# A change to a kernel

A Trainium2 kernel in Tile. Each change is traced through the code before it is run; then its result is given, and at the end why.

## The inputs

From the reference program:

~~~python
D_MODEL = 2048
BATCH = 1
SEQ = 256
DEPTH = 2
N_A_LAYERS = DEPTH // 2
N_B_LAYERS = DEPTH - N_A_LAYERS
RMS_EPS = 1e-6
ROPE_BASE = 10000.0
RET_HEADS = 8
RET_QK_DIM = D_MODEL // RET_HEADS
RET_V_DIM = 2 * D_MODEL // RET_HEADS
RET_CHUNK = 128
MLA_HEADS = D_MODEL // 128
MLA_NOPE_DIM = 128
MLA_ROPE_DIM = 64
MLA_V_DIM = 128
MLA_KV_RANK = 512
MLA_Q_RANK = 3 * MLA_KV_RANK
ATTN_BLOCK = 128
D_FF = 4 * D_MODEL
kernel_name = "yoco_retention_mla_hybrid"
_drawn_inputs = setup_inputs
def setup_inputs(seed: int = 0) -> dict:
    key = jax.random.key(seed)
    ks = jax.random.split(key, 24)
    f32 = jnp.float32
    out_gain = (2.0 * DEPTH) ** -0.5
    def w(k, shape, fan_in, gain=1.0):
        return jax.random.normal(k, shape, f32) * (gain * fan_in ** -0.5)
    def g(k, shape):
        return 1.0 + 0.02 * jax.random.normal(k, shape, f32)
    nA, nB = N_A_LAYERS, N_B_LAYERS
    ret_in_width = 2 * RET_HEADS * RET_QK_DIM + 2 * RET_HEADS * RET_V_DIM
    x = jax.random.normal(ks[0], (BATCH, SEQ, D_MODEL), f32)
    offset = jax.random.randint(ks[1], (BATCH, 1), 0, 1024, dtype=jnp.int32)
    positions = offset + jnp.arange(SEQ, dtype=jnp.int32)[None, :]
    return {
        "x": x,
        "positions": positions,
        "norm_mix": g(ks[2], (DEPTH, D_MODEL)),
        "norm_mlp": g(ks[3], (DEPTH, D_MODEL)),
        "ret_w_in": w(ks[4], (nA, D_MODEL, ret_in_width), D_MODEL),
        "ret_w_out": w(ks[5], (nA, RET_HEADS * RET_V_DIM, D_MODEL), RET_HEADS * RET_V_DIM, out_gain),
        "kv_norm_in": g(ks[6], (D_MODEL,)),
        "mla_w_kv_down": w(ks[7], (D_MODEL, MLA_KV_RANK + MLA_ROPE_DIM), D_MODEL),
        "mla_kv_norm": g(ks[8], (MLA_KV_RANK,)),
        "mla_w_kv_up": w(ks[9], (MLA_KV_RANK, MLA_HEADS * (MLA_NOPE_DIM + MLA_V_DIM)), MLA_KV_RANK),
        "mla_k_nope_norm": g(ks[10], (MLA_NOPE_DIM,)),
        "mla_k_pe_norm": g(ks[11], (MLA_ROPE_DIM,)),
        "mla_w_dq": w(ks[12], (nB, D_MODEL, MLA_Q_RANK), D_MODEL),
        "mla_q_norm": g(ks[13], (nB, MLA_Q_RANK)),
        "mla_w_uq": w(ks[14], (nB, MLA_Q_RANK, MLA_HEADS * (MLA_NOPE_DIM + MLA_ROPE_DIM)), MLA_Q_RANK),
        "mla_q_nope_norm": g(ks[15], (nB, MLA_NOPE_DIM)),
        "mla_q_pe_norm": g(ks[16], (nB, MLA_ROPE_DIM)),
        "mla_w_o": w(ks[17], (nB, MLA_HEADS * MLA_V_DIM, D_MODEL), MLA_HEADS * MLA_V_DIM, out_gain),
        "mlp_w1": w(ks[18], (DEPTH, D_MODEL, D_FF), D_MODEL),
        "mlp_w2": w(ks[19], (DEPTH, D_FF, D_MODEL), D_FF, out_gain),
    }
def setup_inputs(seed=0):
    import zlib
    import numpy as np
    out = dict(_drawn_inputs(seed))
    spreads = {}
    factors = {'norm_mix': 4.4,
     'norm_mlp': 3.551,
     'kv_norm_in': 8.0,
     'mla_kv_norm': 8.0,
     'mla_k_nope_norm': 8.0,
     'mla_k_pe_norm': 8.0,
     'mla_q_norm': 8.0,
     'mla_q_nope_norm': 8.0,
     'mla_q_pe_norm': 8.0}
    for name, (base, spread) in spreads.items():
        noise = np.random.default_rng([zlib.crc32(name.encode()), seed]).standard_normal(out[name].shape)
        drawn = base * np.exp(spread * noise) if base else spread * noise
        out[name] = jnp.asarray(drawn.astype(out[name].dtype))
    for name, factor in factors.items():
        out[name] = (out[name] * factor).astype(out[name].dtype)
    return out
~~~

## The kernel

This version passes the check below.

~~~python
import math
from contextlib import ExitStack
import numpy as np
import concourse.bass as bass
import concourse.tile as tile
from concourse import mybir
from concourse._compat import with_exitstack
F32 = mybir.dt.float32
F32R = mybir.dt.float32r
BF16 = mybir.dt.bfloat16
I32 = mybir.dt.int32
AF = mybir.ActivationFunctionType
ALU = mybir.AluOpType
AX = mybir.AxisListType
PSUM = bass.MemoryType.PSUM
P = 128
NT = 2
S = NT * P
D = 2048
KD = D // P
NB = 4
FF = 4 * D
EPS = 1e-6
RH, RDK, RDV = 8, 256, 512
MH, NOPE, ROPE, MV, KVR, QR = 16, 128, 64, 128, 512, 1536
KV_NBS, Q_NB = (320, 256), 384
GROUPS = (6, 5, 5)
PI = math.pi
G_MIX0, G_MLP0, G_KV, G_MIX1, G_MLP1 = 0, 16, 32, 48, 64
G_CKV, G_CQ, G_KN, G_QN, G_ALL = 80, 84, 96, 97, 98
C_INVR, C_INVM, C_MASK, C_ID, C_ALL = 0, 128, 160, 544, 672
MAGIC = 1.5 * 2.0**23
MAGIC_HI = 1.5 * 2.0**35
def _pi_parts():
    two_pi = 2 * PI
    c1 = round(two_pi * 2**9) / 2**9
    c2 = round((two_pi - c1) * 2**23) / 2**23
    return c1, c2, two_pi - c1 - c2
@with_exitstack
def yoco(ctx: ExitStack, tc: tile.TileContext, a):
    nc = tc.nc
    pool = ctx.enter_context(tc.tile_pool(name="sb", bufs=1))
    psum = ctx.enter_context(tc.tile_pool(name="ps", bufs=1, space=PSUM))
    def f2k(shape, name, dtype=F32):
        return pool.tile([P, *shape], dtype, tag="f2k", bufs=14, name=name)
    def small(w, name):
        return pool.tile([P, w], F32, tag="small", bufs=40, name=name)
    def shaped(t, shape):
        v = t[:, : math.prod(shape)]
        return v.rearrange("p (a b) -> p a b", a=shape[0]) if len(shape) == 2 else v
    def bank(tag, shape, name):
        t = psum.tile([P, 512], F32, tag=tag, bufs=4 if tag == "acc" else 2, name=name)
        return shaped(t, shape)
    def two_banks(name):
        return psum.tile([P, 2, 512], F32, tag="at", bufs=1, name=name)
    def act_tile(name, dtype=F32R):
        return pool.tile([P, 2, 2, S], dtype, tag="act", bufs=20, name=name)
    queue = []
    clock = [0]
    def later(n, fn):
        queue.append((clock[0] + n, len(queue), fn))
    def run_first():
        i = min(range(len(queue)), key=lambda i: queue[i][:2])
        due, _, fn = queue.pop(i)
        fn()
    def tick():
        clock[0] += 1
        while queue and min(q[0] for q in queue) <= clock[0]:
            run_first()
    def need(items, n):
        while len(items) < n:
            run_first()
    gains = pool.tile([P, G_ALL], F32, name="gains")
    cst = pool.tile([P, C_ALL], F32, name="cst")
    pos_i = pool.tile([P, NT], I32, name="pos_i")
    gpe = pool.tile([P, 2 * ROPE], F32, name="gpe")
    nc.scalar.dma_start(gains, a["gains"])
    ident = cst[:, C_ID : C_ID + P]
    mask = cst[:, C_MASK : C_MASK + 3 * P]
    neg_half = pool.tile([P, 16], F32, name="neg_half")
    nc.gpsimd.memset(neg_half, -0.5)
    warm = small(1, "warm")
    nc.scalar.copy(warm, neg_half[:, 0:1])
    x = [[pool.tile([P, 512], F32, name=f"x_{t}_{b}") for b in range(NB)] for t in range(NT)]
    def gain(col):
        return gains[:, col : col + 1]
    def rstd(total, n, w, name):
        m = small(w, f"{name}_m")
        nc.gpsimd.tensor_scalar(m, total, 1.0 / n, EPS, op0=ALU.mult, op1=ALU.add)
        r = small(w, f"{name}_r")
        nc.gpsimd.tensor_tensor(r, m, neg_half[:, :w], op=ALU.pow)
        return r
    def square_sum(src, acc, name):
        junk = pool.tile([P, 512], BF16, tag="junk", bufs=2, name=f"{name}_sq")
        nc.scalar.activation(junk[:, : src.free_size()], src, AF.Square, accum_out=acc)
    def split(h, l, src, scale=None):
        if scale is None:
            nc.scalar.copy(h, src)
            nc.vector.tensor_tensor(l, src, h.bitcast(F32), op=ALU.subtract)
        else:
            nc.scalar.activation(h, src, AF.Copy, scale=scale)
            nc.vector.scalar_tensor_tensor(
                l, src, scale, h.bitcast(F32), op0=ALU.mult, op1=ALU.subtract
            )
    def split_act(v, src, scales=(None, None)):
        if scales == (None, None):
            split(v[:, :, 0], v[:, :, 1], src)
        else:
            for j in range(2):
                split(v[:, j, 0], v[:, j, 1], src[:, j], scales[j])
    def transposed(srcs, name):
        tp = bank("tp", [2, S], name)
        for j in range(2):
            for t in range(NT):
                nc.tensor.transpose(tp[:, j, t * P : (t + 1) * P], srcs(t, j), ident)
        return tp
    def stream(w, chunk, cols, name, use, done=None, before=None):
        raw = pool.tile([P, 2048], F32, tag="raw", bufs=3, name=f"{name}_raw")
        if before is None:
            nc.sync.dma_start(raw[:, :cols], w[chunk])
        n = cols // 2
        for half in range(2):
            src = raw[:, half * n : (half + 1) * n]
            if before is not None:
                nc.sync.dma_start(src, w[chunk][:, half * n : (half + 1) * n])
                before(half)
            wh = pool.tile([P, 1024], F32R, tag="wh", bufs=5, name=f"{name}_wh{half}")
            wl = pool.tile([P, 1024], F32R, tag="wl", bufs=5, name=f"{name}_wl{half}")
            split(wh[:, :n], wl[:, :n], src)
            use(half, wh, wl)
        if done is not None:
            queue.append((clock[0] + 1, -1, done))
        tick()
    def piece(w, chunk, acc, act, g, nk, nb, name, before=None, done=None):
        if before is None:
            need(act, 2 * g + 2)
        def use(half, wh, wl):
            for j in range(2):
                k = g * 4 + half * 2 + j
                rh, rl = (v[:, j * nb : (j + 1) * nb] for v in (wh, wl))
                for t in range(NT):
                    ah, al = (act[k // 2][:, j, i, t * P : (t + 1) * P] for i in range(2))
                    nc.tensor.matmul(acc[t], ah, rh, start=k == 0, stop=False)
                    nc.tensor.matmul(acc[t], ah, rl, start=False, stop=False)
                    nc.tensor.matmul(acc[t], al, rh, start=False, stop=k == nk - 1)
        stream(
            w, chunk, 4 * nb, f"{name}{g}", use, done and (lambda: done(acc)),
            before and (lambda half: before(2 * g + half)),
        )
    def gemm_t(w, chunk0, act, nk, name, done):
        acc = accs(512, name)
        n = nk // 8
        for g in range(n):
            need(act, 4 * g + 4)
            def use(half, wh, wl):
                for j in range(4):
                    k = g * 8 + half * 4 + j
                    a = act[k // 2][:, k % 2]
                    for f in range(2):
                        cols = slice(j * 256 + f * P, j * 256 + (f + 1) * P)
                        def low():
                            nc.tensor.matmul(acc[f][:, 0:S], wl[:, cols], a[:, 0], start=False, stop=False)
                        if k > 0:
                            low()
                        nc.tensor.matmul(
                            acc[f], wh[:, cols], a.rearrange("p i s -> p (i s)"), start=k == 0, stop=k == nk - 1
                        )
                        if k == 0:
                            low()
            stream(w, chunk0 + g, 2048, f"{name}{g}", use, (lambda: done(acc)) if g == n - 1 else None)
    def accs(nb, name):
        return [bank("acc", [nb], f"{name}_acc{t}") for t in range(NT)]
    def gemm(w, chunk0, act, nk, nb, name, done, before=None):
        acc = accs(nb, name)
        n = nk // 4
        for g in range(n - 1):
            piece(w, chunk0 + g, acc, act, g, nk, nb, name, before)
        last_piece(w, chunk0, acc, act, nk, nb, name, done, before)
    def last_piece(w, chunk0, acc, act, nk, nb, name, done, before=None):
        g = nk // 4 - 1
        piece(w, chunk0 + g, acc, act, g, nk, nb, name, before, done)
    def gemm_blocks(w, chunk_of, act, nk, name, done):
        n = nk // 4
        first = [accs(512, f"{name}{b}") for b in range(2)]
        for b in range(2):
            for g in range(n - 1):
                piece(w, chunk_of(b) + g, first[b], act, g, nk, 512, f"{name}{b}")
        for b in range(2):
            last_piece(w, chunk_of(b), first[b], act, nk, 512, f"{name}{b}", lambda acc, b=b: done(b, acc))
        for b in range(2, NB):
            gemm(w, chunk_of(b), act, nk, 512, f"{name}{b}", lambda acc, b=b: done(b, acc))
    def x_block_t(b, g0s, outs, name):
        for k2 in range(2):
            tp = transposed(
                lambda t, j: x[t][b][:, (2 * k2 + j) * P : (2 * k2 + j + 1) * P], f"{name}_tp{b}{k2}"
            )
            for g0, out in zip(g0s, outs):
                v = act_tile(f"{name}{g0}_{b}{k2}")
                split_act(v, tp, [gain(g0 + b * 4 + k2 * 2 + j) for j in range(2)])
                out.append(v)
    def x_rstd(ss, name):
        r = []
        for t in range(NT):
            tot = small(1, f"{name}_tot{t}")
            nc.vector.reduce_sum(tot, ss[t], axis=AX.X)
            r.append(rstd(tot, D, 1, f"{name}{t}"))
        return r
    def add_to_x(acc, b, ss, name, scales=None):
        for t in range(NT):
            if scales is None:
                nc.vector.tensor_tensor(x[t][b], acc[t], x[t][b], op=ALU.add)
            else:
                nc.vector.scalar_tensor_tensor(x[t][b], acc[t], scales[t], x[t][b], op0=ALU.mult, op1=ALU.add)
            if ss is not None:
                square_sum(x[t][b], ss[t][:, b : b + 1], f"{name}_{t}{b}")
    def into_next(ss, g0s, outs, r, name):
        def done(b, acc, scales=None):
            add_to_x(acc, b, ss, name, scales)
            later(1, lambda: x_block_t(b, g0s, outs, name))
            if b == NB - 1:
                r.extend(x_rstd(ss, name))
        return done
    c1, c2, c3 = _pi_parts()
    pos_f = pool.tile([P, NT], F32, name="pos_f")
    def sincos(inv, w, name):
        n = NT * w
        ang = f2k([NT, w], f"{name}_ang")
        for t in range(NT):
            nc.vector.tensor_scalar(ang[:, t], inv, pos_f[:, t : t + 1], None, op0=ALU.mult)
        flat = ang.rearrange("p t w -> p (t w)")
        k = f2k([2, n], f"{name}_k")
        for i in range(2):
            nc.vector.tensor_scalar(k[:, i], flat, 1 / (2 * PI), 0.25 * i, op0=ALU.mult, op1=ALU.add)
        nc.vector.tensor_scalar(k, k, MAGIC, -MAGIC, op0=ALU.add, op1=ALU.add)
        kh = f2k([2, n], f"{name}_kh")
        nc.vector.tensor_scalar(kh, k, MAGIC_HI, -MAGIC_HI, op0=ALU.add, op1=ALU.add)
        kl = f2k([2, n], f"{name}_kl")
        nc.vector.tensor_tensor(kl, k, kh, op=ALU.subtract)
        r = f2k([2, n], f"{name}_rr")
        both = flat.unsqueeze(1).to_broadcast([P, 2, n])
        nc.vector.scalar_tensor_tensor(r, kh, -c1, both, op0=ALU.mult, op1=ALU.add)
        for kk, c in ((kl, c1), (kh, c2), (kl, c2), (k, c3)):
            nc.vector.scalar_tensor_tensor(r, kk, -c, r, op0=ALU.mult, op1=ALU.add)
        nc.vector.tensor_scalar(r[:, 1], r[:, 1], PI / 2, None, op0=ALU.add)
        nc.vector.tensor_scalar(k, r, 1 / (2 * PI), MAGIC, op0=ALU.mult, op1=ALU.add)
        nc.vector.tensor_scalar(k, k, -MAGIC, None, op0=ALU.add)
        for c in (c1, c2 + c3):
            nc.vector.scalar_tensor_tensor(r, k, -c, r, op0=ALU.mult, op1=ALU.add)
        lim = 3.1415925
        nc.vector.tensor_scalar(r, r, lim, -lim, op0=ALU.min, op1=ALU.max)
        sc = f2k([2, NT, w], f"{name}_sc")
        nc.scalar.activation(sc.rearrange("p i t w -> p i (t w)"), r, AF.Sin)
        return sc
    scale = (NOPE + ROPE) ** -0.5
    rope_tab = pool.tile([P, 2, S], F32, name="rope_tab")
    pe_tabs = [[pool.tile([P, 2, ROPE], F32, name=f"petab{t}{i}") for i in range(2)] for t in range(NT)]
    gqn = pool.tile([P, 1], F32, name="gqn")
    def mla_tables():
        sm = sincos(cst[:, C_INVM : C_INVM + 32], 32, "tm")
        for t in range(NT):
            for i, s in ((0, 1.0), (1, scale)):
                tab = pe_tabs[t][i]
                g = gpe[:, i * ROPE : (i + 1) * ROPE]
                for half in range(2):
                    cols = slice(half * 32, half * 32 + 32)
                    other = slice(32 - half * 32, 64 - half * 32)
                    nc.vector.scalar_tensor_tensor(
                        tab[:, 0, cols], sm[:, 1, t], s, g[:, cols], op0=ALU.mult, op1=ALU.mult
                    )
                    nc.vector.scalar_tensor_tensor(
                        tab[:, 1, cols], sm[:, 0, t], s * (2 * half - 1), g[:, other], op0=ALU.mult, op1=ALU.mult
                    )
    def ret_tables():
        nc.vector.tensor_copy(pos_f, pos_i)
        ret_sc.append(sincos(cst[:, C_INVR : C_INVR + 128], 128, "tr"))
    def scale_tables():
        r0.extend(x_rstd(ss0, "n0"))
        (sc,) = ret_sc
        scaled = f2k([2, NT, P], "tr_scaled")
        for t in range(NT):
            nc.vector.tensor_scalar(scaled[:, :, t], sc[:, :, t], r0[t], None, op0=ALU.mult)
        def turn():
            nc.scalar.copy(rope_tab, transposed(lambda t, j: scaled[:, j, t], "tr_tp"))
        later(1, turn)
    act0, r0, y_act, ret_sc = [], [], [], []
    def first_inputs(c):
        t = f2k([2, S], f"x0t_{c}")
        nc.sync.dma_start(t, a["xt"][:, 2 * c : 2 * c + 2, :])
        v = act_tile(f"a0_{c}")
        split_act(v, t, [gain(G_MIX0 + 2 * c + j) for j in range(2)])
        act0.append(v)
    ss0 = [small(NB, f"ss0_{t}") for t in range(NT)]
    def load_x(b):
        for t in range(NT):
            nc.sync.dma_start(x[t][b], a["x"][t * P : (t + 1) * P, b * 512 : (b + 1) * 512])
            square_sum(x[t][b], ss0[t][:, b : b + 1], f"n0_{t}{b}")
    def start(half):
        first_inputs(half)
        if half == 3:
            nc.sync.dma_start(pos_i, a["pos"])
            nc.sync.dma_start(cst, a["cst"])
            nc.sync.dma_start(gpe, a["gpe"])
        if half == 7:
            later(1, ret_tables)
            later(2, lambda: (load_x(0), load_x(1)))
            later(3, lambda: (load_x(2), load_x(3), scale_tables()))
            later(12, mla_tables)
    def ret_rope(acc, out, name, wait):
        u = f2k([2, S], f"{name}_u")
        for i in range(2):
            nc.scalar.copy(u[:, i], acc[i][:, S:])
            nc.vector.tensor_tensor(u[:, i], acc[i][:, 0:S], u[:, i], op=ALU.add)
        def rotate():
            q = f2k([2, S], f"{name}_q")
            v = f2k([2, S], f"{name}_v")
            cos = rope_tab[:, 1].unsqueeze(1).to_broadcast([P, 2, S])
            nc.vector.tensor_tensor(q, u, cos, op=ALU.mult)
            for i in range(2):
                nc.vector.tensor_tensor(v[:, i], u[:, 1 - i], rope_tab[:, 0], op=ALU.mult)
            nc.vector.tensor_tensor(q[:, 0], q[:, 0], v[:, 0], op=ALU.subtract)
            nc.vector.tensor_tensor(q[:, 1], q[:, 1], v[:, 1], op=ALU.add)
            out.append(q)
        later(wait, rotate)
    def ret_scores(h, qk, out):
        dec = f2k([S], f"dec{h}")
        nc.sync.dma_start(dec, a["decay"][h])
        def go():
            q, k = qk
            sc = bank("tp", [3 * P], f"sc{h}")
            for m in range(NT):
                dst = sc[:, m * S : m * S + S - m * P]
                for j in range(2):
                    nc.tensor.matmul(dst, k[:, j, m * P : (m + 1) * P], q[:, j, m * P : S], start=j == 0, stop=j == 1)
            st = f2k([3 * P], f"st{h}")
            nc.vector.tensor_tensor(st[:, 0:S], sc[:, 0:S], dec, op=ALU.mult)
            nc.vector.tensor_tensor(st[:, S:], sc[:, S:], dec[:, 0:P], op=ALU.mult)
            sh = f2k([3 * P], f"sh{h}", F32R)
            sl = f2k([3 * P], f"sl{h}", F32R)
            split(sh, sl, st)
            out.extend((sh, sl))
        return go
    def ret_out(h, s, v, gate):
        o = two_banks(f"o{h}")
        ys = []
        for t in range(NT):
            for m in range(t + 1):
                lo = m * S + (t - m) * P
                sh, sl = (i[:, lo : lo + P] for i in s)
                vh, vl = v[m]
                nc.tensor.matmul(o[:, t], sh, vh, start=m == 0, stop=False)
                nc.tensor.matmul(o[:, t], sh, vl, start=False, stop=False)
                nc.tensor.matmul(o[:, t], sl, vh, start=False, stop=m == t)
        for t in range(NT):
            so = small(1, f"so{h}{t}")
            square_sum(o[:, t], so, f"o{h}{t}")
            ro = rstd(so, RDV, 1, f"o{h}{t}")
            y = f2k([512], f"y{h}{t}")
            nc.vector.scalar_tensor_tensor(y, o[:, t], ro, gate[t], op0=ALU.mult, op1=ALU.mult)
            ys.append(y)
        def turn():
            for k2 in range(2):
                tp = transposed(lambda t, j: ys[t][:, (2 * k2 + j) * P : (2 * k2 + j + 1) * P], f"ytp{h}{k2}")
                yt = act_tile(f"y{h}{k2}")
                split_act(yt, tp)
                y_act.append(yt)
        later(2, turn)
    for h in range(RH):
        qk, gate, v, s = [], [], [], []
        wait = 5 if h == 0 else 0
        def gated(acc, h=h, gate=gate, wait=wait):
            src = acc
            if wait:
                src = [f2k([512], f"gate_raw{t}") for t in range(NT)]
                for t in range(NT):
                    nc.scalar.copy(src[t], acc[t])
            def silu():
                for t in range(NT):
                    g = f2k([512], f"gate{h}{t}")
                    nc.scalar.activation(g, src[t], AF.Silu, scale=r0[t])
                    gate.append(g)
            later(wait, silu)
        def valued(acc, h=h, v=v, s=s, gate=gate):
            for t in range(NT):
                vh = f2k([512], f"vh{h}{t}", F32R)
                vl = f2k([512], f"vl{h}{t}", F32R)
                split(vh, vl, acc[t], r0[t])
                v.append((vh, vl))
            later(1, lambda: ret_out(h, s, v, gate))
        def keyed(acc, h=h, qk=qk, s=s, wait=wait):
            ret_rope(acc, qk, f"rk{h}", max(wait - 4, 0))
            later(max(wait - 4, 0) + 1, ret_scores(h, qk, s))
        gemm(a["ret_w_gv"], h * 4, act0, KD, 512, f"rg{h}", gated, None if h else start)
        gemm_t(
            a["ret_w_qk"], h * 2, act0, KD, f"rq{h}",
            lambda acc, h=h, qk=qk, wait=wait: ret_rope(acc, qk, f"rq{h}", max(wait - 2, 0)),
        )
        gemm_t(a["ret_w_qk"], (RH + h) * 2, act0, KD, f"rk{h}", keyed)
        gemm(a["ret_w_gv"], (RH + h) * 4, act0, KD, 512, f"rv{h}", valued)
    ss = [small(NB, f"ss1_{t}") for t in range(NT)]
    act, r = [], []
    gemm_blocks(
        a["ret_w_out"], lambda b: b * 8, y_act, 32, "ro", into_next(ss, [G_MLP0], [act], r, "n1")
    )
    def mlp(layer, act, r, done):
        w1, w2 = a[f"mlp_w1_{layer}"], a[f"mlp_w2_{layer}"]
        f0 = 0
        r_sq = []
        for gi, nf in enumerate(GROUPS):
            hid = []
            def up(acc, f):
                u = f2k([2, S], f"u{layer}_{f}")
                for i in range(2):
                    nc.scalar.copy(u[:, i], acc[i][:, S:])
                    nc.vector.tensor_tensor(u[:, i], acc[i][:, 0:S], u[:, i], op=ALU.add)
                nc.vector.scalar_tensor_tensor(u, u, 0.0, u, op0=ALU.max, op1=ALU.mult)
                v = act_tile(f"hid{layer}_{f}")
                split_act(v, u)
                hid.append(v)
            for f in range(2 * f0, 2 * (f0 + nf)):
                gemm_t(w1, f * 2, act, KD, f"u{layer}_{f}", lambda acc, f=f: up(acc, f))
            if gi == 0:
                for t in range(NT):
                    rr = small(1, f"rr{layer}{t}")
                    nc.vector.tensor_tensor(rr, r[t], r[t], op=ALU.mult)
                    r_sq.append(rr)
            for b in range(NB):
                def add(acc, b=b, last=gi == len(GROUPS) - 1):
                    if last:
                        done(b, acc, r_sq)
                    else:
                        add_to_x(acc, b, None, "", r_sq)
                gemm(w2, b * 16 + f0, hid, 4 * nf, 512, f"d{layer}_{gi}{b}", add)
            f0 += nf
    ss = [small(NB, f"ss2_{t}") for t in range(NT)]
    act_kv, act_q, r2 = [], [], []
    mlp(0, act, r, into_next(ss, [G_KV, G_MIX1], [act_kv, act_q], r2, "n2"))
    need(r2, 2)
    def pe_rope(dst, u, src, t, i, heads):
        def tab(j, lo, n):
            return pe_tabs[t][i][:, j, lo : lo + n].unsqueeze(1).to_broadcast([P, heads, n])
        nc.vector.tensor_tensor(dst, src, tab(0, 0, 64), op=ALU.mult)
        nc.vector.tensor_tensor(u[:, :, 0:32], src[:, :, 32:64], tab(1, 0, 32), op=ALU.mult)
        nc.vector.tensor_tensor(u[:, :, 32:64], src[:, :, 0:32], tab(1, 32, 32), op=ALU.mult)
        nc.vector.tensor_tensor(dst, dst, u, op=ALU.add)
    down = [[], []]
    sck = [small(2, f"sck{t}") for t in range(NT)]
    rc, ckv = [], []
    kpe_t = pool.tile([P, S], F32, name="kpe_t")
    def downed(acc, b):
        for t in range(NT):
            d = f2k([KV_NBS[b]], f"down{t}{b}")
            nc.scalar.activation(d, acc[t], AF.Copy, scale=r2[t])
            down[t].append(d)
            square_sum(d[:, 0:S], sck[t][:, b : b + 1], f"ck{t}{b}")
        if b == 0:
            return
        kps = []
        for t in range(NT):
            tot = small(1, f"cktot{t}")
            nc.vector.reduce_sum(tot, sck[t], axis=AX.X)
            rc.append(rstd(tot, KVR, 1, f"ck{t}"))
            spe = small(1, f"spe{t}")
            raw = down[t][0][:, S:]
            square_sum(raw, spe, f"kpe{t}")
            rp = rstd(spe, ROPE, 1, f"kpe{t}")
            kp = f2k([2, 2, ROPE], f"kp{t}")
            nc.vector.tensor_scalar(kp[:, 1, 1], raw, rp, None, op0=ALU.mult)
            pe_rope(kp[:, 0, 0:1], kp[:, 1, 0:1], kp[:, 1, 1:2], t, 0, 1)
            nc.vector.tensor_copy(kp[:, 0, 1], kp[:, 0, 0])
            kps.append(kp)
        def turn():
            tp = bank("tp", [S], "kpe_tp")
            for t in range(NT):
                nc.tensor.transpose(tp[:, t * P : (t + 1) * P], kps[t][:, 0].rearrange("p h c -> p (h c)"), ident)
            nc.scalar.copy(kpe_t, tp)
            for k2 in range(2):
                tp = transposed(lambda t, j: down[t][k2][:, j * P : (j + 1) * P], f"ckvtp{k2}")
                v = act_tile(f"ckv{k2}")
                split_act(v, tp, [gain(G_CKV + 2 * k2 + j) for j in range(2)])
                ckv.append(v)
        later(2, turn)
    for b in range(2):
        gemm(a[f"mla_w_kv_down_{b}"], 0, act_kv, KD, KV_NBS[b], f"kd{b}", lambda acc, b=b: downed(acc, b))
    ssq = [small(3, f"ssq{t}") for t in range(NT)]
    cq, rq = [], []
    def queried(acc, b):
        cqb = []
        for t in range(NT):
            c = f2k([512], f"cq{b}{t}")
            nc.scalar.activation(c, acc[t], AF.Copy, scale=r2[t])
            square_sum(c, ssq[t][:, b : b + 1], f"cq{b}{t}")
            cqb.append(c)
            if b == 2:
                tot = small(1, f"cqtot{t}")
                nc.vector.reduce_sum(tot, ssq[t], axis=AX.X)
                rq.append(rstd(tot, QR, 1, f"cq{t}"))
        def turn():
            for k2 in range(2):
                tp = transposed(lambda t, j: cqb[t][:, (2 * k2 + j) * P : (2 * k2 + j + 1) * P], f"cqtp{b}{k2}")
                v = act_tile(f"cq{b}{k2}")
                split_act(v, tp, [gain(G_CQ + b * 4 + 2 * k2 + j) for j in range(2)])
                cq.append(v)
        later(1, turn)
    for b in range(3):
        gemm(a["mla_w_dq"], b * 4, act_q, KD, 512, f"dq{b}", lambda acc, b=b: queried(acc, b))
    k_t, v_s = [], []
    def keyed(acc, b):
        kv = act_tile(f"kv{b}", F32)
        kt, vt = kv[:, 0], kv[:, 1].rearrange("p t (h c) -> p t h c", h=2)
        v_s.append(vt)
        kr = []
        for t in range(NT):
            src = acc[t].rearrange("p (h c) -> p h c", h=2)
            k = f2k([2, 2, NOPE], f"kn{b}{t}")
            nc.scalar.activation(k[:, 0], src[:, :, 0:NOPE], AF.Copy, scale=rc[t])
            nc.scalar.activation(vt[:, t], src[:, :, NOPE:], AF.Copy, scale=rc[t])
            nc.vector.tensor_tensor(k[:, 1], k[:, 0], k[:, 0], op=ALU.mult)
            s2 = small(2, f"skn{b}{t}")
            nc.vector.reduce_sum(s2, k[:, 1], axis=AX.X)
            rn = rstd(s2, NOPE, 2, f"kn{b}{t}")
            nc.vector.tensor_tensor(k[:, 1], k[:, 0], rn.unsqueeze(2).to_broadcast([P, 2, NOPE]), op=ALU.mult)
            kr.append(k)
        def turn():
            tp = transposed(lambda t, j: kr[t][:, 1, j], f"kntp{b}")
            nc.scalar.activation(kt, tp, AF.Copy, scale=gain(G_KN))
            k_t.append(kt)
        later(2, turn)
    for b in range(8):
        gemm(a["mla_w_kv_up"], b, ckv, 4, 512, f"ku{b}", lambda acc, b=b: keyed(acc, b))
    nc.vector.tensor_scalar(gqn, gain(G_QN), scale, None, op0=ALU.mult)
    o_act = []
    def query(acc, b):
        qr = []
        for t in range(NT):
            q = f2k([2, 192], f"qs{b}{t}")
            nc.scalar.activation(q.rearrange("p h c -> p (h c)"), acc[t], AF.Copy, scale=rq[t])
            u = f2k([2, 192], f"qu{b}{t}")
            nc.vector.tensor_tensor(u, q, q, op=ALU.mult)
            s4 = small(4, f"sq{b}{t}")
            nc.vector.reduce_sum(s4[:, 0:2], u[:, :, 0:NOPE], axis=AX.X)
            nc.vector.reduce_sum(s4[:, 2:4], u[:, :, NOPE:], axis=AX.X)
            rn = rstd(s4[:, 0:2], NOPE, 2, f"qn{b}{t}")
            rp = rstd(s4[:, 2:4], ROPE, 2, f"qp{b}{t}")
            nc.vector.tensor_tensor(
                q[:, :, 0:NOPE], q[:, :, 0:NOPE], rn.unsqueeze(2).to_broadcast([P, 2, NOPE]), op=ALU.mult
            )
            nc.vector.tensor_tensor(
                q[:, :, NOPE:], q[:, :, NOPE:], rp.unsqueeze(2).to_broadcast([P, 2, ROPE]), op=ALU.mult
            )
            flat = u.rearrange("p h c -> p (h c)")
            pe = flat[:, 0 : 2 * ROPE]
            tmp = flat[:, 2 * ROPE : 4 * ROPE].rearrange("p (h c) -> p h c", h=2)
            pe_rope(pe.rearrange("p (h c) -> p h c", h=2), tmp, q[:, :, NOPE:], t, 1, 2)
            qr.append((q, pe))
        def turn():
            tp = transposed(lambda t, j: qr[t][0][:, j, 0:NOPE], f"qntp{b}")
            qt = f2k([2, S], f"qt{b}")
            nc.scalar.activation(qt, tp, AF.Copy, scale=gqn)
            tp = bank("tp", [S], f"qptp{b}")
            for t in range(NT):
                nc.tensor.transpose(tp[:, t * P : (t + 1) * P], qr[t][1], ident)
            qpe = f2k([S], f"qpe{b}")
            nc.scalar.copy(qpe, tp)
            later(1, lambda: score(b, qt, qpe))
        later(3, turn)
    def score(b, qt, qpe):
        sc = two_banks(f"s{b}")
        for hh in range(2):
            rows = slice(hh * ROPE, (hh + 1) * ROPE)
            for t in range(NT):
                dst = sc[:, hh, t * P : t * P + (t + 1) * P]
                qs = slice(t * P, (t + 1) * P)
                n = (t + 1) * P
                nc.tensor.matmul(dst, qt[:, hh, qs], k_t[b][:, hh, :n], start=True, stop=False)
                nc.tensor.matmul(dst, qpe[rows, qs], kpe_t[rows, :n], start=False, stop=True)
        p = [f2k([2, (t + 1) * P], f"p{b}{t}") for t in range(NT)]
        for t in range(NT):
            cols = slice(t * P, t * P + (t + 1) * P)
            cut = mask[:, cols].unsqueeze(1).to_broadcast([P, 2, (t + 1) * P])
            nc.vector.tensor_tensor(p[t], sc[:, :, cols], cut, op=ALU.add)
        neg = small(4, f"mx{b}")
        den = small(4, f"den{b}")
        inv = small(4, f"inv{b}")
        for t in range(NT):
            nc.vector.tensor_reduce(neg[:, 2 * t : 2 * t + 2], p[t], axis=AX.X, op=ALU.max, negate=True)
        for t in range(NT):
            for hh in range(2):
                i = 2 * t + hh
                view = p[t][:, hh]
                nc.scalar.activation(view, view, AF.Exp, bias=neg[:, i : i + 1], accum_out=den[:, i : i + 1])
        nc.vector.reciprocal(inv, den)
        for t in range(NT):
            for hh in range(2):
                i = 2 * t + hh
                view = p[t][:, hh]
                nc.vector.tensor_scalar(view, view, inv[:, i : i + 1], None, op0=ALU.mult)
        def turn():
            pt = []
            for hh in range(2):
                tp = bank("tp", [3 * P], f"ptp{b}{hh}")
                for i, src in enumerate((p[0][:, hh], p[1][:, hh, 0:P], p[1][:, hh, P:])):
                    nc.tensor.transpose(tp[:, i * P : (i + 1) * P], src, ident)
                o = f2k([3 * P], f"pt{b}{hh}")
                nc.scalar.copy(o, tp)
                pt.append(o)
            later(1, lambda: values(b, pt))
        later(2, turn)
    def values(b, pt):
        o = bank("tp", [2, S], f"ao{b}")
        for hh in range(2):
            nc.tensor.matmul(o[:, hh], v_s[b][:, 0, hh], pt[hh][:, 0:S], start=True, stop=False)
            nc.tensor.matmul(o[:, hh, P:S], v_s[b][:, 1, hh], pt[hh][:, S:], start=False, stop=True)
        v = act_tile(f"ot{b}")
        split_act(v, o)
        o_act.append(v)
    for b in range(8):
        gemm(a["mla_w_uq"], b * 3, cq, 12, Q_NB, f"uq{b}", lambda acc, b=b: query(acc, b))
    ss = [small(NB, f"ss3_{t}") for t in range(NT)]
    act, r = [], []
    gemm_blocks(a["mla_w_o"], lambda b: b * 4, o_act, KD, "wo", into_next(ss, [G_MLP1], [act], r, "n3"))
    def finish(b, acc, scales):
        add_to_x(acc, b, None, "", scales)
        for t in range(NT):
            nc.sync.dma_start(a["out"][t * P : (t + 1) * P, b * 512 : (b + 1) * 512], x[t][b])
    mlp(1, act, r, finish)
    while queue:
        run_first()
def _chunks(w, nb, kb=4):
    k, n = w.shape
    w = w.reshape(k // (kb * P), kb, P, n // nb, nb).transpose(3, 0, 2, 1, 4)
    return np.ascontiguousarray(w).reshape(-1, P, kb * nb)
def _constants():
    f = np.float32
    inv = []
    for dim in (RDK, ROPE):
        e = np.arange(0, dim, 2, dtype=np.float64) / dim
        inv.append(f(1.0) / (10000.0**e).astype(f))
    row = np.concatenate(inv)
    cst = np.zeros((P, C_ALL), f)
    cst[:, C_INVR : C_INVR + 160] = row
    i = np.arange(P)
    causal = np.where(i[None, :] <= i[:, None], 0.0, -1e30)
    cst[:, C_MASK : C_MASK + 3 * P] = np.concatenate([causal, np.zeros((P, P)), causal], axis=1)
    cst[:, C_ID : C_ID + P] = np.eye(P)
    lg = np.log1p(-np.exp2(-5.0 - np.arange(RH, dtype=np.float64)))
    diff = np.arange(S)[None, :] - i[:, None]
    dec = np.where(diff >= 0, np.exp(np.maximum(diff, 0) * lg[:, None, None]), 0.0) * RDK**-0.5
    return cst, dec.astype(f)
def kernel(**inputs):
    import concourse.bacc as bacc
    from concourse.bass_utils import run_bass_kernel_spmd
    g = {n: np.asarray(v) for n, v in inputs.items()}
    x = g["x"][0]
    def cols(v):
        return v.reshape(-1, P).T
    mix, mlp = g["norm_mix"], g["norm_mlp"]
    gains = np.concatenate(
        [cols(v) for v in (
            mix[0], mlp[0], g["kv_norm_in"], mix[1], mlp[1], g["mla_kv_norm"], g["mla_q_norm"][0],
            g["mla_k_nope_norm"], g["mla_q_nope_norm"][0],
        )], axis=1)
    gpe = np.concatenate([g["mla_k_pe_norm"], g["mla_q_pe_norm"][0]])
    cst, dec = _constants()
    w_in = g["ret_w_in"][0]
    arrays = {
        "x": x,
        "xt": x.T.reshape(KD, P, S).transpose(1, 0, 2),
        "pos": g["positions"].reshape(NT, P).T,
        "gains": gains,
        "gpe": np.broadcast_to(gpe, (P, 2 * ROPE)),
        "cst": cst,
        "decay": dec,
        "ret_w_qk": _chunks(w_in[:, : 2 * RH * RDK], RDK, 8),
        "ret_w_gv": _chunks(np.concatenate([w_in[:, -RH * RDV :], w_in[:, 2 * RH * RDK : -RH * RDV]], axis=1), RDV),
        "ret_w_out": _chunks(g["ret_w_out"][0], 512),
        "mla_w_kv_up": _chunks(g["mla_w_kv_up"], 512),
        "mla_w_dq": _chunks(g["mla_w_dq"][0], 512),
        "mla_w_uq": _chunks(g["mla_w_uq"][0], Q_NB),
        "mla_w_o": _chunks(g["mla_w_o"][0], 512),
    }
    down = g["mla_w_kv_down"]
    arrays["mla_w_kv_down_0"] = _chunks(np.concatenate([down[:, :256], down[:, 512:]], axis=1), KV_NBS[0])
    arrays["mla_w_kv_down_1"] = _chunks(down[:, 256:512], KV_NBS[1])
    for i in range(2):
        arrays[f"mlp_w1_{i}"] = _chunks(g["mlp_w1"][i], 256, 8)
        arrays[f"mlp_w2_{i}"] = _chunks(g["mlp_w2"][i], 512)
    arrays = {n: np.ascontiguousarray(v) for n, v in arrays.items()}
    nc = bacc.Bacc("TRN2", target_bir_lowering=False, num_devices=1)
    aps = {
        n: nc.dram_tensor(f"in_{n}", v.shape, mybir.dt.from_np(v.dtype), kind="ExternalInput").ap()
        for n, v in arrays.items()
    }
    aps["out"] = nc.dram_tensor("out_0", (S, D), F32, kind="ExternalOutput").ap()
    with tile.TileContext(nc) as tc:
        yoco(tc, aps)
    r = run_bass_kernel_spmd(nc, [{f"in_{n}": v for n, v in arrays.items()}], core_ids=[0])
    return r.results[0]["out_0"].reshape(1, S, D)
~~~

## The check

Each version is built for the chip and then run in the instruction-level simulator with its race detector on. The run must end, and the outputs must be finite and agree with the reference within bounds. A version can fail by a data race, a semaphore race, a deadlock, NaN or inf, wrong values, a read of memory that it has not written, or a refusal by the build. The simulator fills memory that was never written with NaN and refuses most reads of bytes that still belong to an earlier tile. Tile gives a tile its slot at its first write; tiles of one tag take their slots in the order in which the code first writes them, while other ready work may be reordered; a deadlock over slots is found when the kernel is built.

## Change 1, to the kernel above

~~~diff
--- before.py
+++ after.py
@@ -1,3 +1,4 @@
+import itertools
 import math
 from contextlib import ExitStack
 import numpy as np
@@ -19,10 +20,9 @@
 D = 2048
 KD = D // P
 NB = 4
-FF = 4 * D
 EPS = 1e-6
 RH, RDK, RDV = 8, 256, 512
-MH, NOPE, ROPE, MV, KVR, QR = 16, 128, 64, 128, 512, 1536
+NOPE, ROPE, MV, KVR, QR = 128, 64, 128, 512, 1536
 KV_NBS, Q_NB = (320, 256), 384
 GROUPS = (6, 5, 5)
 PI = math.pi
@@ -56,9 +56,9 @@
     def act_tile(name, dtype=F32R):
         return pool.tile([P, 2, 2, S], dtype, tag="act", bufs=20, name=name)
     queue = []
-    clock = [0]
+    clock, count = [0], itertools.count()
     def later(n, fn):
-        queue.append((clock[0] + n, len(queue), fn))
+        queue.append((clock[0] + n, next(count), fn))
     def run_first():
         i = min(range(len(queue)), key=lambda i: queue[i][:2])
         due, _, fn = queue.pop(i)
@@ -120,13 +120,21 @@
             nc.sync.dma_start(raw[:, :cols], w[chunk])
         n = cols // 2
         for half in range(2):
-            src = raw[:, half * n : (half + 1) * n]
-            if before is not None:
-                nc.sync.dma_start(src, w[chunk][:, half * n : (half + 1) * n])
-                before(half)
             wh = pool.tile([P, 1024], F32R, tag="wh", bufs=5, name=f"{name}_wh{half}")
             wl = pool.tile([P, 1024], F32R, tag="wl", bufs=5, name=f"{name}_wl{half}")
-            split(wh[:, :n], wl[:, :n], src)
+            cuts = 1
+            if before is not None:
+                cuts = 1 if half else 2
+                m = n // cuts
+                for i in range(cuts):
+                    lo = half * n + i * m
+                    nc.sync.dma_start(raw[:, lo : lo + m], w[chunk][:, lo : lo + m])
+                    if i == 0:
+                        before(half)
+            m = n // cuts
+            for i in range(cuts):
+                lo = half * n + i * m
+                split(wh[:, i * m : (i + 1) * m], wl[:, i * m : (i + 1) * m], raw[:, lo : lo + m])
             use(half, wh, wl)
         if done is not None:
             queue.append((clock[0] + 1, -1, done))
@@ -205,20 +213,30 @@
             nc.vector.reduce_sum(tot, ss[t], axis=AX.X)
             r.append(rstd(tot, D, 1, f"{name}{t}"))
         return r
-    def add_to_x(acc, b, ss, name, scales=None):
-        for t in range(NT):
-            if scales is None:
-                nc.vector.tensor_tensor(x[t][b], acc[t], x[t][b], op=ALU.add)
-            else:
-                nc.vector.scalar_tensor_tensor(x[t][b], acc[t], scales[t], x[t][b], op0=ALU.mult, op1=ALU.add)
+    def add_to_x(acc, b, ss, name):
+        for t in range(NT):
+            nc.vector.tensor_tensor(x[t][b], acc[t], x[t][b], op=ALU.add)
             if ss is not None:
                 square_sum(x[t][b], ss[t][:, b : b + 1], f"{name}_{t}{b}")
-    def into_next(ss, g0s, outs, r, name):
-        def done(b, acc, scales=None):
-            add_to_x(acc, b, ss, name, scales)
+    row = pool.tile([P, S], F32, name="row")
+    def token_row(r, row, name):
+        wide = f2k([NT, P], f"{name}_wide")
+        for t in range(NT):
+            nc.vector.tensor_copy(wide[:, t], r[t].to_broadcast([P, P]))
+        def turn():
+            tp = bank("tp", [S], f"{name}_rtp")
+            for t in range(NT):
+                nc.tensor.transpose(tp[:, t * P : (t + 1) * P], wide[:, t], ident)
+            nc.scalar.copy(row, tp)
+        later(1, turn)
+    def into_next(ss, g0s, outs, r, name, row=None):
+        def done(b, acc):
+            add_to_x(acc, b, ss, name)
             later(1, lambda: x_block_t(b, g0s, outs, name))
             if b == NB - 1:
                 r.extend(x_rstd(ss, name))
+                if row is not None:
+                    token_row(r, row, name)
         return done
     c1, c2, c3 = _pi_parts()
     pos_f = pool.tile([P, NT], F32, name="pos_f")
@@ -226,37 +244,43 @@
         n = NT * w
         ang = f2k([NT, w], f"{name}_ang")
         for t in range(NT):
-            nc.vector.tensor_scalar(ang[:, t], inv, pos_f[:, t : t + 1], None, op0=ALU.mult)
+            nc.gpsimd.tensor_scalar(ang[:, t], inv, pos_f[:, t : t + 1], None, op0=ALU.mult)
         flat = ang.rearrange("p t w -> p (t w)")
         k = f2k([2, n], f"{name}_k")
         for i in range(2):
-            nc.vector.tensor_scalar(k[:, i], flat, 1 / (2 * PI), 0.25 * i, op0=ALU.mult, op1=ALU.add)
-        nc.vector.tensor_scalar(k, k, MAGIC, -MAGIC, op0=ALU.add, op1=ALU.add)
+            nc.gpsimd.tensor_scalar(k[:, i], flat, 1 / (2 * PI), 0.25 * i, op0=ALU.mult, op1=ALU.add)
+        nc.gpsimd.tensor_scalar(k, k, MAGIC, -MAGIC, op0=ALU.add, op1=ALU.add)
         kh = f2k([2, n], f"{name}_kh")
-        nc.vector.tensor_scalar(kh, k, MAGIC_HI, -MAGIC_HI, op0=ALU.add, op1=ALU.add)
+        nc.gpsimd.tensor_scalar(kh, k, MAGIC_HI, -MAGIC_HI, op0=ALU.add, op1=ALU.add)
         kl = f2k([2, n], f"{name}_kl")
-        nc.vector.tensor_tensor(kl, k, kh, op=ALU.subtract)
+        nc.gpsimd.tensor_tensor(kl, k, kh, op=ALU.subtract)
         r = f2k([2, n], f"{name}_rr")
         both = flat.unsqueeze(1).to_broadcast([P, 2, n])
-        nc.vector.scalar_tensor_tensor(r, kh, -c1, both, op0=ALU.mult, op1=ALU.add)
+        part = f2k([2, n], f"{name}_part")
+        def less(dst, src, kk, c):
+            nc.gpsimd.tensor_scalar(part, kk, c, None, op0=ALU.mult)
+            nc.gpsimd.tensor_tensor(dst, src, part, op=ALU.subtract)
+        less(r, both, kh, c1)
         for kk, c in ((kl, c1), (kh, c2), (kl, c2), (k, c3)):
-            nc.vector.scalar_tensor_tensor(r, kk, -c, r, op0=ALU.mult, op1=ALU.add)
-        nc.vector.tensor_scalar(r[:, 1], r[:, 1], PI / 2, None, op0=ALU.add)
-        nc.vector.tensor_scalar(k, r, 1 / (2 * PI), MAGIC, op0=ALU.mult, op1=ALU.add)
-        nc.vector.tensor_scalar(k, k, -MAGIC, None, op0=ALU.add)
+            less(r, r, kk, c)
+        nc.gpsimd.tensor_scalar(r[:, 1], r[:, 1], PI / 2, None, op0=ALU.add)
+        nc.gpsimd.tensor_scalar(k, r, 1 / (2 * PI), MAGIC, op0=ALU.mult, op1=ALU.add)
+        nc.gpsimd.tensor_scalar(k, k, -MAGIC, None, op0=ALU.add)
         for c in (c1, c2 + c3):
-            nc.vector.scalar_tensor_tensor(r, k, -c, r, op0=ALU.mult, op1=ALU.add)
+            less(r, r, k, c)
         lim = 3.1415925
-        nc.vector.tensor_scalar(r, r, lim, -lim, op0=ALU.min, op1=ALU.max)
-        sc = f2k([2, NT, w], f"{name}_sc")
-        nc.scalar.activation(sc.rearrange("p i t w -> p i (t w)"), r, AF.Sin)
-        return sc
+        nc.gpsimd.tensor_scalar(r, r, lim, -lim, op0=ALU.min, op1=ALU.max)
+        def finish():
+            sc = f2k([2, NT, w], f"{name}_sc")
+            nc.scalar.activation(sc.rearrange("p i t w -> p i (t w)"), r, AF.Sin)
+            return sc
+        return finish
     scale = (NOPE + ROPE) ** -0.5
     rope_tab = pool.tile([P, 2, S], F32, name="rope_tab")
     pe_tabs = [[pool.tile([P, 2, ROPE], F32, name=f"petab{t}{i}") for i in range(2)] for t in range(NT)]
     gqn = pool.tile([P, 1], F32, name="gqn")
     def mla_tables():
-        sm = sincos(cst[:, C_INVM : C_INVM + 32], 32, "tm")
+        sm = mla_sc[0]()
         for t in range(NT):
             for i, s in ((0, 1.0), (1, scale)):
                 tab = pe_tabs[t][i]
@@ -275,14 +299,14 @@
         ret_sc.append(sincos(cst[:, C_INVR : C_INVR + 128], 128, "tr"))
     def scale_tables():
         r0.extend(x_rstd(ss0, "n0"))
-        (sc,) = ret_sc
+        sc = ret_sc[0]()
         scaled = f2k([2, NT, P], "tr_scaled")
         for t in range(NT):
             nc.vector.tensor_scalar(scaled[:, :, t], sc[:, :, t], r0[t], None, op0=ALU.mult)
         def turn():
             nc.scalar.copy(rope_tab, transposed(lambda t, j: scaled[:, j, t], "tr_tp"))
         later(1, turn)
-    act0, r0, y_act, ret_sc = [], [], [], []
+    act0, r0, y_act, ret_sc, mla_sc = [], [], [], [], []
     def first_inputs(c):
         t = f2k([2, S], f"x0t_{c}")
         nc.sync.dma_start(t, a["xt"][:, 2 * c : 2 * c + 2, :])
@@ -300,11 +324,14 @@
             nc.sync.dma_start(pos_i, a["pos"])
             nc.sync.dma_start(cst, a["cst"])
             nc.sync.dma_start(gpe, a["gpe"])
+        if half == 5:
+            ret_tables()
         if half == 7:
-            later(1, ret_tables)
-            later(2, lambda: (load_x(0), load_x(1)))
-            later(3, lambda: (load_x(2), load_x(3), scale_tables()))
-            later(12, mla_tables)
+            for b in range(NB):
+                later(2 + b, lambda b=b: load_x(b))
+            later(5, scale_tables)
+            later(12, lambda: mla_sc.append(sincos(cst[:, C_INVM : C_INVM + 32], 32, "tm")))
+            later(20, mla_tables)
     def ret_rope(acc, out, name, wait):
         u = f2k([2, S], f"{name}_u")
         for i in range(2):
@@ -366,7 +393,7 @@
         later(2, turn)
     for h in range(RH):
         qk, gate, v, s = [], [], [], []
-        wait = 5 if h == 0 else 0
+        wait = 7 if h == 0 else 0
         def gated(acc, h=h, gate=gate, wait=wait):
             src = acc
             if wait:
@@ -399,12 +426,11 @@
     ss = [small(NB, f"ss1_{t}") for t in range(NT)]
     act, r = [], []
     gemm_blocks(
-        a["ret_w_out"], lambda b: b * 8, y_act, 32, "ro", into_next(ss, [G_MLP0], [act], r, "n1")
+        a["ret_w_out"], lambda b: b * 8, y_act, 32, "ro", into_next(ss, [G_MLP0], [act], r, "n1", row)
     )
-    def mlp(layer, act, r, done):
+    def mlp(layer, act, row, done):
         w1, w2 = a[f"mlp_w1_{layer}"], a[f"mlp_w2_{layer}"]
         f0 = 0
-        r_sq = []
         for gi, nf in enumerate(GROUPS):
             hid = []
             def up(acc, f):
@@ -412,28 +438,25 @@
                 for i in range(2):
                     nc.scalar.copy(u[:, i], acc[i][:, S:])
                     nc.vector.tensor_tensor(u[:, i], acc[i][:, 0:S], u[:, i], op=ALU.add)
-                nc.vector.scalar_tensor_tensor(u, u, 0.0, u, op0=ALU.max, op1=ALU.mult)
+                both = row.unsqueeze(1).to_broadcast([P, 2, S])
+                nc.vector.scalar_tensor_tensor(u, u, 0.0, both, op0=ALU.max, op1=ALU.mult)
+                nc.scalar.activation(u, u, AF.Square)
                 v = act_tile(f"hid{layer}_{f}")
                 split_act(v, u)
                 hid.append(v)
             for f in range(2 * f0, 2 * (f0 + nf)):
                 gemm_t(w1, f * 2, act, KD, f"u{layer}_{f}", lambda acc, f=f: up(acc, f))
-            if gi == 0:
-                for t in range(NT):
-                    rr = small(1, f"rr{layer}{t}")
-                    nc.vector.tensor_tensor(rr, r[t], r[t], op=ALU.mult)
-                    r_sq.append(rr)
             for b in range(NB):
                 def add(acc, b=b, last=gi == len(GROUPS) - 1):
                     if last:
-                        done(b, acc, r_sq)
+                        done(b, acc)
                     else:
-                        add_to_x(acc, b, None, "", r_sq)
+                        add_to_x(acc, b, None, "")
                 gemm(w2, b * 16 + f0, hid, 4 * nf, 512, f"d{layer}_{gi}{b}", add)
             f0 += nf
     ss = [small(NB, f"ss2_{t}") for t in range(NT)]
     act_kv, act_q, r2 = [], [], []
-    mlp(0, act, r, into_next(ss, [G_KV, G_MIX1], [act_kv, act_q], r2, "n2"))
+    mlp(0, act, row, into_next(ss, [G_KV, G_MIX1], [act_kv, act_q], r2, "n2"))
     need(r2, 2)
     def pe_rope(dst, u, src, t, i, heads):
         def tab(j, lo, n):
@@ -617,12 +640,12 @@
         gemm(a["mla_w_uq"], b * 3, cq, 12, Q_NB, f"uq{b}", lambda acc, b=b: query(acc, b))
     ss = [small(NB, f"ss3_{t}") for t in range(NT)]
     act, r = [], []
-    gemm_blocks(a["mla_w_o"], lambda b: b * 4, o_act, KD, "wo", into_next(ss, [G_MLP1], [act], r, "n3"))
-    def finish(b, acc, scales):
-        add_to_x(acc, b, None, "", scales)
+    gemm_blocks(a["mla_w_o"], lambda b: b * 4, o_act, KD, "wo", into_next(ss, [G_MLP1], [act], r, "n3", row))
+    def finish(b, acc):
+        add_to_x(acc, b, None, "")
         for t in range(NT):
             nc.sync.dma_start(a["out"][t * P : (t + 1) * P, b * 512 : (b + 1) * 512], x[t][b])
-    mlp(1, act, r, finish)
+    mlp(1, act, row, finish)
     while queue:
         run_first()
 def _chunks(w, nb, kb=4):
~~~

### Trace

1. The hunks, in order.
- The `itertools` import is added, and `FF` and `MH` are removed.
- `later` takes its tie-break from `next(count)` instead of `len(queue)`.
- `stream`: tags `raw`, `wh` and `wl`. With `before`, half 0 loads and splits in two cuts.
- `add_to_x` loses its scales. A new `row` tile [P,256] F32 appears, with `token_row` (one `f2k` tile, one `tp` bank) and a `row` argument on `into_next`.
- `sincos` moves to `nc.gpsimd`, gains a `part` tile, and defers its Sin to `finish`.
- `mla_tables` and `scale_tables` call the deferred functions, and `mla_sc` is added.
- `start`: `ret_tables` runs at half 5, loads are spread over due times, and head 0 has `wait` 7.
- `mlp`: `r_sq` goes. The token scale is applied before an in-place Square.

2. Removed names. Does any printed line still use `FF` or `MH`? The body uses `KD`, `RH`, `NOPE`, `ROPE`, `KVR`, `QR` and the literals 8 and 16. Neither name remains.

3. `stream` with `before`, cols 2048, n=1024.
- Half 0: `cuts`=2, m=512. The DMA fills raw 0:512, then `before(0)` runs, then the DMA fills 512:1024. The splits write wh 0:512 from raw 0:512 and wh 512:1024 from raw 512:1024.
- Half 1: `cuts`=1, m=1024. raw 1024:2048 is loaded and split into wh 0:1024.
- Without `before`, `cuts`=1 and m=n. For kv-down block 0, cols=1280, so n=640 and half 1 reads raw 640:1280.
- Does `use` find its activation? k//2 = 2g+half, and `before` appended exactly that tile to `act0` (g=3, half=1: index 7). Every byte that `use` reads is written first.

4. Queue schedule for head 0. The four gv pieces run at clocks 0 to 3. `start(3)` at clock 1 loads `pos_i`, `cst` and `gpe`. `start(5)` at clock 2 runs `ret_tables`, so its reads of `pos_i` and `C_INVR` follow those DMAs. `start(7)` at clock 3 queues:
- `load_x(0..3)` due 5, 6, 7, 8;
- `scale_tables` due 8, with a higher count than `load_x(3)`;
- the tm sincos due 15 and `mla_tables` due 23.

5. Does every head 0 consumer follow its producer?
- Clock 4: `gated` copies the raw gates; `silu` is due 11.
- Clock 6: `ret_rope` q, rotate due 6+5=11.
- Clock 8: `keyed` runs first (key -1), with rotate due 8+3=11 and scores due 12. Then `load_x(3)`, then `scale_tables`, which fills `r0`, runs `ret_sc[0]()` and queues `turn`.
- Clock 9: `rope_tab` is written.
- Clock 11: `silu`, rotate q, rotate k, in count order, so `q, k = qk` keeps its meaning.
- Clock 12: `valued` reads `r0`, then `go` fills `s`.
- Clock 13: `ret_out` reads `s`, `v` and `gate`, all filled.

For h≥1 the waits are 0 and 1 as before, and the monotone count gives FIFO ties. `mla_sc` is filled at 15 and read at 23, long before `pe_rope` reads `pe_tabs`.

6. `f2k` slots, 14 of 2048 B. Through half 7 the tiles are x0t 0 to 5, then ang, k, kh, kl, rr, part, then x0t 6 and 7: 14 in all even with no release. Afterwards only rr stays live. At clock 8 the live set is rr, two raw gates, two u, dec, sc, scaled: 8. At clock 11 it stays under 10. At clock 15 the six tm tiles join two ys: 8. The tm rr then stays to 23. At clock 21 it adds one to two gates, q, k, dec, st, sh, sl: 9. At clock 25, with tm rr gone, ret_out holds sh, sl, four v, two gates and two y: 10. No slot cycle forms.

7. The GpSimd arithmetic. Are the operands legal? All are SBUF; the Trainium skill's GPSIMD page forbids only PSUM access here, and each lane stays in its partition, so no core reads what another core wrote. `less` computes kk·c and then src−product. Positions reach at most 1023+255=1278, so |k| ≤ about 204 and `kh` is 0 (spacing 4096). `kl`·c1 is an 8-bit by 12-bit product and `kl`·c2 is also short, both exact in fp32, so splitting the fused operation loses nothing there. The c3 product is tiny. `less(r, both, kh, c1)` writes all of `r` before `less(r, r, ...)` reads it; `part` is rewritten in order under tracked dependencies. The final clamp to ±3.1415925 remains ahead of Sin.

8. `finish` shapes. `sc` is [2,NT,w], viewed as [P,2,NT·w], against r [P,2,n] with n=NT·w. They agree, and each `finish` runs once.

9. `token_row`. `wide[:, t]` holds r[t] repeated over 128 columns with tokens on partitions. The transpose puts r of token q in column q on every partition. `row[:, t*P+q]` is therefore the rstd of token t·128+q. `up` holds features on partitions and tokens over S, since `gemm_t` uses `wh` as the stationary operand. The axis is right.

10. Is `row` written before the first `up`? Let clock c be the tick that runs `done(3)`: it queues `x_block_t(3)` and then `turn`, both due c+1. u0 with g=0 needs only 4 act tiles, already made from blocks 0 and 1 (if the queue must be forced, it runs in the same order). Its tick to c+1 runs `x_block_t(3)`, then `turn`. Only after g=1, at c+2, does `up` read `row`. Could `need(act, 8)` skip `turn`? `turn` has already run by then. For layer 1 the same schedule rewrites `row` after all layer 0 reads; Tile orders that write-after-read.

11. MLP value. Before: relu(u)·u, then r² after w2. Now (relu(u)·r)² = relu(u)²·r², and w2 sums over features per token, so the result is equal up to rounding. Square runs before `split_act`, whose high and low parts both derive from the squared u. `add_to_x` then adds without a scale, in all three groups and in `finish(b, acc)`. The call `done(b, acc)` matches both signatures. `into_next` for n2 leaves `row` as None, and layer 0's n2 `r2` is still filled for `need(r2, 2)`.

12. PSUM and `act` slots. `token_row` uses one of two `tp` banks after the x_block transposes. While the 16 `y_act` tiles are live, four act slots remain, for blocks 0 and 1. Blocks 2 and 3 wait for the b=3 matmuls, which need no `tp`, so the new `tp` tile behind them cannot block that release. `row` delays only hid tiles; the accumulators are freed by writes into `u`, before the `row` read. The banks stay 4+2+2=8.

13. Space. Growth is `row`, 1024 B. Tags: f2k 28672, act 81920, raw 24576, wh and wl 40960, x 16384, junk 2048, small about 1280; fixed tiles with `row` about 9900. The total is about 205760 B against about 212992 B usable, so it fits. Small tiles fall by the removed `rr` pairs.

14. Weighing. No fault was found in order, slots, shapes or algebra. The riskiest new access is the read of `row` in `up`; it is closed by `later(1, turn)` inside `done(3)`, which comes due one stream before the first `up`. Residual doubt lies in GpSimd rounding between the two operations of the MAGIC steps, and in builder acceptance of those forms. The forecast is a pass.

Verdict before the run: it passes the check (chance of passing: 88 in 100).

### Result

The version passed the check.

## Why change 1 passed

A near version read memory that it had not written, or went out of bounds:

~~~text
RuntimeError: Attempt to read data for sbuf tensor row_78 (id: 20) accessed memory that's uninitialized
~~~

From that version to this one:

~~~diff
--- before.py
+++ after.py
@@ -229,5 +229,5 @@
                 nc.tensor.transpose(tp[:, t * P : (t + 1) * P], wide[:, t], ident)
             nc.scalar.copy(row, tp)
-        later(2, turn)
+        later(1, turn)
     def into_next(ss, g0s, outs, r, name, row=None):
         def done(b, acc):
@@ -281,5 +281,5 @@
     gqn = pool.tile([P, 1], F32, name="gqn")
     def mla_tables():
-        sm = sincos(cst[:, C_INVM : C_INVM + 32], 32, "tm")()
+        sm = mla_sc[0]()
         for t in range(NT):
             for i, s in ((0, 1.0), (1, scale)):
@@ -307,5 +307,5 @@
             nc.scalar.copy(rope_tab, transposed(lambda t, j: scaled[:, j, t], "tr_tp"))
         later(1, turn)
-    act0, r0, y_act, ret_sc = [], [], [], []
+    act0, r0, y_act, ret_sc, mla_sc = [], [], [], [], []
     def first_inputs(c):
         t = f2k([2, S], f"x0t_{c}")
@@ -325,10 +325,12 @@
             nc.sync.dma_start(cst, a["cst"])
             nc.sync.dma_start(gpe, a["gpe"])
+        if half == 5:
+            ret_tables()
         if half == 7:
-            later(1, ret_tables)
             for b in range(NB):
                 later(2 + b, lambda b=b: load_x(b))
             later(5, scale_tables)
-            later(12, mla_tables)
+            later(12, lambda: mla_sc.append(sincos(cst[:, C_INVM : C_INVM + 32], 32, "tm")))
+            later(20, mla_tables)
     def ret_rope(acc, out, name, wait):
         u = f2k([2, S], f"{name}_u")
~~~

The easiest place to break was the first read of `row` in `up`. The last `ro` stream's tick, at clock c, runs `done(3)`, which queues `x_block_t(3)` for c+1 and, through `token_row`, `turn`. `gemm_t` for hidden block 0 has 16 // 8 = 2 streams. The second queues its callback as `queue.append((clock[0] + 1, -1, done))`, so `up` carries key (c+2, -1).

With `later(1, turn)` the transposes and `nc.scalar.copy(row, tp)` are emitted in the tick to c+1, a stream before `up`. The near version had `later(2, turn)`, key (c+2, count). The -1 sorts first, so `up` was emitted ahead of the only writer of `row`. Its read of `both` then met no earlier write, and Tile had nothing to order it behind. The message names exactly that tensor: `row_78`, uninitialized.

The deciding rule is in the code: `run_first` takes the smallest `queue[i][:2]`. Tile derives dependencies from that emission order. In layer 1 the same delay would likely have read layer 0's `row` silently (not run).

The values hold because (relu(u)·r)² equals relu(u)²·r² per token, and the second GEMM sums only over features. The places from which `ret_tables`, the tm `sincos` and `mla_tables` are called also differ from the near version, but none touches `row`.

The trace in hindsight. Step 10 decided it: `turn` runs in the tick to c+1, and `up` reads `row` at c+2. It placed both correctly, though it left out that a delay of 2 would lose the tie to the -1 key. Recounted: head 0's due times 5 to 8, 15 and 23, the `f2k` counts of 14, 8, 9 and 10, and the sum near 205760 B against about 208 KiB all hold. The result settles step 14's two doubts for the checker: the build takes the GpSimd forms, and the values stay within bounds. It settles nothing about the chip.

To carry over. When a deferred callback becomes the only writer of a shared tile, work out its (due, tie-break) key and that of the first reader. A reader queued with -1 wins an equal due time, so a writer queued with `later` must come due at least one tick earlier, unless a `need` forces it to run before the reader is queued.
